# A change to a kernel

A Trainium2 kernel in raw Bass. Each change is traced through the code before it is run; then its result is given, and at the end why.

## The inputs

From the reference program:

~~~python
D_MODEL = 1024
BATCH = 1
SEQ = 256
DEPTH = 2
DEC_BATCH = 1
DEC_SEQ = 256
PAST_LEN = 128
HEAD_DIM = 64
N_Q_HEADS = 8
N_KV_HEADS = 2
Q_PER_KV = N_Q_HEADS // N_KV_HEADS
ATTN_WIDTH = N_Q_HEADS * HEAD_DIM
KV_WIDTH = N_KV_HEADS * HEAD_DIM
WINDOW = 128
ATTN_BLOCK = 128
KEY_SPAN = ATTN_BLOCK + 2 * WINDOW
ROPE_THETA = 10000.0
SSD_HEADS = 16
SSD_HEAD_DIM = 64
SSD_WIDTH = SSD_HEADS * SSD_HEAD_DIM
SSD_GROUPS = 2
SSD_HEADS_PER_GROUP = SSD_HEADS // SSD_GROUPS
SSD_STATE = 128
SSD_CONV = 5
SSD_CHUNK = 128
XBC_WIDTH = SSD_WIDTH + 2 * SSD_GROUPS * SSD_STATE
MIX_WIDTH = ATTN_WIDTH + SSD_WIDTH
IN_PROJ_WIDTH = ATTN_WIDTH + 2 * KV_WIDTH + SSD_WIDTH + XBC_WIDTH + 2 * SSD_HEADS
D_FF = 2816
FFN_CONV = 3
DEEPNORM_ALPHA = (2 * DEPTH) ** 0.25
DEEPNORM_BETA = (8 * DEPTH) ** -0.25
EPS = 1e-5
MASK_VALUE = -1e30
kernel_name = "hymba_style_bidir_ssd_swa_encoder"
_drawn_inputs = setup_inputs
def setup_inputs(seed: int = 0) -> dict:
    key = jax.random.key(seed)
    ks = jax.random.split(key, 24)
    f32 = jnp.float32
    nrm = lambda k, shape: jax.random.normal(k, shape, dtype=f32)
    dt0 = jnp.exp(jax.random.uniform(ks[9], (DEPTH, 2, SSD_HEADS), dtype=f32,
                                     minval=math.log(1e-3), maxval=math.log(1e-1)))
    return {
        "x_prompt": nrm(ks[0], (BATCH, SEQ, D_MODEL)),
        "x_sample": nrm(ks[1], (DEC_BATCH, DEC_SEQ, D_MODEL)),
        "ln_in_g": 1.0 + 0.02 * nrm(ks[2], (D_MODEL,)),
        "ln_in_b": 0.02 * nrm(ks[3], (D_MODEL,)),
        "w_in": nrm(ks[4], (DEPTH, D_MODEL, IN_PROJ_WIDTH)) * D_MODEL ** -0.5,
        "attn_sink": 0.5 * nrm(ks[5], (DEPTH, N_Q_HEADS)),
        "ssd_conv_w": nrm(ks[6], (DEPTH, SSD_CONV, XBC_WIDTH)) * SSD_CONV ** -0.5,
        "ssd_conv_b": 0.02 * nrm(ks[7], (DEPTH, XBC_WIDTH)),
        "ssd_a_log": jnp.log(jax.random.uniform(ks[8], (DEPTH, 2, SSD_HEADS), dtype=f32, minval=1.0, maxval=16.0)),
        "ssd_dt_bias": dt0 + jnp.log(-jnp.expm1(-dt0)),
        "ssd_d": 1.0 + 0.02 * nrm(ks[10], (DEPTH, SSD_HEADS)),
        "ssd_norm_g": 1.0 + 0.02 * nrm(ks[11], (DEPTH, SSD_WIDTH)),
        "w_out": nrm(ks[12], (DEPTH, MIX_WIDTH, D_MODEL)) * (MIX_WIDTH ** -0.5 * DEEPNORM_BETA),
        "ln1_g": 1.0 + 0.02 * nrm(ks[13], (DEPTH, D_MODEL)),
        "ln1_b": 0.02 * nrm(ks[14], (DEPTH, D_MODEL)),
        "w_up": nrm(ks[15], (DEPTH, D_MODEL, 2 * D_FF)) * D_MODEL ** -0.5,
        "ffn_conv_w": nrm(ks[16], (DEPTH, FFN_CONV, D_FF)) * FFN_CONV ** -0.5,
        "ffn_conv_b": 0.02 * nrm(ks[17], (DEPTH, D_FF)),
        "w_down": nrm(ks[18], (DEPTH, D_FF, D_MODEL)) * (D_FF ** -0.5 * DEEPNORM_BETA),
        "ln2_g": 1.0 + 0.02 * nrm(ks[19], (DEPTH, D_MODEL)),
        "ln2_b": 0.02 * nrm(ks[20], (DEPTH, D_MODEL)),
    }
def setup_inputs(seed=0):
    import zlib
    import numpy as np
    out = dict(_drawn_inputs(seed))
    spreads = {}
    factors = {'attn_sink': 8.0,
     'ssd_conv_b': 4.431,
     'ssd_d': 8.0,
     'ssd_norm_g': 6.741,
     'ffn_conv_b': 8.0}
    for name, (base, spread) in spreads.items():
        noise = np.random.default_rng([zlib.crc32(name.encode()), seed]).standard_normal(out[name].shape)
        drawn = base * np.exp(spread * noise) if base else spread * noise
        out[name] = __import__('jax').numpy.asarray(drawn.astype(out[name].dtype))
    for name, factor in factors.items():
        out[name] = (out[name] * factor).astype(out[name].dtype)
    return out
~~~

## The kernel

This version passes the check below. Parts that the changes do not touch are left out, as marked.

~~~python
from contextlib import ExitStack
import numpy as np
import concourse.bass as bass
from concourse import mybir
F32 = mybir.dt.float32
F32R = mybir.dt.float32r
ALU = mybir.AluOpType
ACT = mybir.ActivationFunctionType
AX_X = mybir.AxisListType.X
P = 128
DEPTH, D_MODEL, SEQ, NSEQ = 2, 1024, 256, 2
TOK = NSEQ * SEQ
BLK = 128
NBLK = TOK // BLK
HEAD = 64
QPK = 4
SSD_HEADS, SSD_WIDTH, STATE = 16, 1024, 128
HPG = 8
D_FF = 2816
CT = D_MODEL // P
FT = D_FF // P
ALPHA = (2 * DEPTH) ** 0.25
EPS = 1e-5
MASK = -1e30
SCALE = HEAD ** -0.5
U_DT = 0
U_K, U_V, U_Q = 1, 2, 3
U_CONV = 7
N_CONV = 12
U_Z = U_CONV + N_CONV
U_OUT = 27
N_OUT = 12
U_UP = U_OUT + N_OUT
U_DOWN = U_UP + 2 * FT
UNITS = U_DOWN + FT
RING = 5
AHEAD = RING - 1
LAST = 3
PM = {}
PF = {}
def _columns(table, widths):
    at = 0
    for name, w in widths:
        table[name] = (at, at + w)
        at += w
    return at
PM_W = _columns(PM, [("conv_w", N_CONV * 5), ("conv_b", N_CONV), ("norm_g", CT), ("sink", 8),
                     ("a_log", 32), ("dt_bias", 32), ("d_col", CT)])
PF_W = _columns(PF, [("conv_w", FT * 3), ("conv_b", FT), ("ln1_g", CT), ("ln1_b", CT),
                     ("ln2_g", CT), ("ln2_b", CT)])
CN = {}
CN_W = _columns(CN, [("ident", P), ("eps", 1), ("ln_g", CT), ("ln_b", CT), ("upper", P), ("lower", P), ("after", P),
                     ("before", P), ("cos", SEQ), ("sin", SEQ),
                     ("delta", HPG), ("neg_low", 1), ("is_a", 1), ("is_b", 1), ("a_of", 2), ("b_of", 2), ("cap", P)])
PAIRS = [(g, t) for g in range(2) for t in range(NBLK)]
PRODS = [(i, kind) for i in range(len(PAIRS)) for kind in ("fwd", "bwd", "off")]
CN_HEAD = CN["upper"][0]
ATTN = [(t, m) for t in range(NBLK) for m in range(2)]
A0 = 8
TOP = float(np.finfo(np.float32).max)
def mixer_schedule():
    steps = []
    for n in range(U_OUT):
# ... lines 64 to 69 left out
        if n == 1:
            steps += [("DTT", 0), ("SP", 0)]
        if n == 3:
            steps += [("AA", 0), ("AO", 0), ("SM", 0)]
        if n - 1 == U_V:
            steps += [("VT", 0)]
        if n == U_K:
# ... lines 77 to 79 left out
        a = n - 19
        if a >= 1:
            steps += [("SF", a), ("SE", 3 * a + 2)]
        steps += [("SH" if a >= 0 else "S", n + AHEAD)]
        if 0 <= i < 8:
            steps += [("AX", i)]
        steps += [("F", n)]
        if 0 <= i < 8:
            steps += [("AD", i), ("AN", i)]
        if n == 15:
# ... lines 90 to 102 left out
            steps += [("SILU", n - U_CONV)]
            if n - U_CONV >= 4:
                steps += [("XS", n - U_CONV)]
        if n == 17:
            steps += [("SB", 0), ("SE", 0), ("SC", 0)]
        elif n == 18:
            steps += [("SE", 1), ("SF", 0), ("SE", 2)]
        elif a >= 0:
# ... lines 111 to 114 left out
            steps += [("SW", a), ("SO", a)]
            if a < 7:
                steps += [("SC", a + 1), ("SE", 3 * a + 4)]
            steps += [("SL", n + AHEAD)]
            if a >= 1:
                steps += [("SY", a - 1)]
        if n == 23:
# ... lines 122 to 136 left out
SCHED = mixer_schedule()
FIRST_BANK = 2
PAIR_BANK = (2, 0, 4, 6)
TP_BANKS = ((2, 3, 0, 1), (4, 5, 6, 7))
NORMS = 2 * DEPTH + 1
def unit_bank(n):
    return FIRST_BANK + n if n < 2 else n % 2
def trunk(nc, x_in, units, pm_d, pf_d, cn_d, gb_d, h_d, y_d):
    ctx = ExitStack()
    with ctx:
        def sb(name, shape, dt=F32):
            return ctx.enter_context(nc.sbuf_tensor(name, shape, dt))
        def sem(name):
            return ctx.enter_context(nc.semaphore(name))
        STEP = 2048
# ... lines 152 to 157 left out
        KB = 1024
        ARENA_KB = 106
        arena_h = sb("arena_h", [P, CT * TOK])
        arena = sb("arena", [P, ARENA_KB * KB // 4])
        base_h = nc.sbuf_base - ARENA_KB * KB - CT * TOK * 4
# ... lines 163 to 165 left out
        st = sb("st", [P, NBLK, 4])
# ... lines 167 to 176 left out
        def at(name, kb, shape, dtype=F32, start=None):
            return nc.alloc_sbuf_tensor_at(name, shape, dtype, offset=(base if start is None else start) + int(kb * KB))
        hb = at("hb", 0, [P, NBLK, D_MODEL], start=base_h)
# ... lines 180 to 184 left out
        off_w = at("off_w", 16, [P, 2, NBLK, P], F32R)
# ... lines 186 to 199 left out
        heads = [at(f"heads{t}", kb, [P, HPG, P], F32R) for t, kb in enumerate((20, 24, 34, 38))]
        sp = at("sp", 90, [P, 8, 128])
# ... lines 202 to 210 left out
        hfm = at("hfm", 94, [P, CT, SEQ])
        gb = at("gb", 94, [P, 2, D_MODEL])
        junk = at("junk", 102, [P, D_MODEL])
        y1 = at("y1", 88, [P, D_MODEL])
        std = at("std", 92, [P, TOK])
        uhi = at("uhi", 0, [P, FT, TOK], F32R)
        ulo = at("ulo", 44, [P, FT, TOK], F32R)
# ... lines 218 to 220 left out
        ps = ctx.enter_context(nc.psum_tensor("ps", [P, 8, 512], F32))
        def f(view):
            return view.bitcast(F32)
        def cst(name, lo=0, hi=None):
            a, b = CN[name]
            return cn[:, a + lo:(b if hi is None else a + hi)]
        def pmc(name, lo=0, hi=None):
            a, b = PM[name]
            return pm[:, a + lo:(b if hi is None else a + hi)]
        ident = cst("ident")
        cn_head, cn_loaded, avg_set = sem("cn_head"), sem("cn_loaded"), sem("avg_set")
        x_loaded = [sem(f"x_loaded{t}") for t in range(NBLK)]
        pm_loaded, pf_loaded = sem("pm_loaded"), sem("pf_loaded")
        raw_loaded = [sem(f"raw_loaded{k}") for k in range(RING)]
        unit_hi, unit_split, unit_used = sem("unit_hi"), sem("unit_split"), sem("unit_used")
        y_stored = sem("y_stored")
        link = sem("dve_link")
        dt_copied, dt_abs, dt_exp = sem("dt_copied"), sem("dt_abs"), sem("dt_exp")
        dtx_done, la_done, dt_floor = sem("dtx_done"), sem("la_done"), sem("dt_floor")
        dt_log, ln_done = sem("dt_log"), sem("ln_done")
        own_high, off_high, own_split, off_split = sem("own_high"), sem("off_high"), sem("own_split"), sem("off_split")
        cum_done, own_done, off_done, heads_done = sem("cum_done"), sem("own_done"), sem("off_done"), sem("heads_done")
        ln_zeroed = sem("ln_zeroed")
# ... lines 244 to 257 left out
        acc_done, ln_sum, ln_mu, ln_var = sem("acc_done"), sem("ln_sum"), sem("ln_mu"), sem("ln_var")
        ln_std, ln_rstd, ln_normed = sem("ln_std"), sem("ln_rstd"), sem("ln_normed")
        ln_table, ln_half = sem("ln_table"), sem("ln_half")
        tp_full, fm_even, fm_odd, ln_hi = sem("tp_full"), sem("fm_even"), sem("fm_odd"), sem("ln_hi")
        h_spilled, h_loaded, gb_loaded, affined = sem("h_spilled"), sem("h_loaded"), sem("gb_loaded"), sem("affined")
        y_scaled, y_ready = sem("y_scaled"), sem("y_ready")
        h_low, h_lows = sem("h_low"), sem("h_lows")
        glu_center, glu_taps, glu_silu = sem("glu_center"), sem("glu_taps"), sem("glu_silu")
        glu_done, glu_hi, glu_ready = sem("glu_done"), sem("glu_hi"), sem("glu_ready")
        aux_use, y_use = {}, {}
        aux_free, y_free = [], []
        aux_counted, y_counted = {}, {}
        def take(use, free, counted, key, releases, counts=True):
            use[key] = len(free)
            free.append(releases)
            if counts:
                counted[key] = len(counted) + 1
        n_t = 0
        for what, i in SCHED:
# ... lines 277 to 300 left out
        AUX_N, Y_N = len(aux_counted), len(y_counted)
        def aux_bank(key):
            return 6 + aux_use[key] % 2
        def y_bank(key):
            return 4 + y_use[key] % 2
        def wait_aux_free(eng, L, key):
            n = aux_use[key] - 2
            if n >= 0:
                for s, per, count in aux_free[n]:
                    eng.wait_ge(s, L * per + count)
        def wait_y_free(eng, L, key):
            n = y_use[key] - 2
            if n >= 0:
                for s, per, count in y_free[n]:
                    eng.wait_ge(s, L * per + count)
        def wait_aux_full(eng, L, key):
            eng.wait_ge(aux_full, L * AUX_N + aux_counted[key])
        def wait_y_full(eng, L, key):
            eng.wait_ge(y_full, L * Y_N + y_counted[key])
        def unit(L, n):
            return L * UNITS + n
        def wait_high_low(eng, idx, s, j):
            if j == 0:
                eng.wait_ge(h_low, idx * NSEQ + s + 1)
            else:
                eng.wait_ge(h_lows, (idx * NSEQ + s) * 3 + j)
        def transposed(s, c):
            return ps[:, TP_BANKS[s][c // 2], (c % 2) * SEQ:(c % 2 + 1) * SEQ]
        def pair_of(x, s, j):
            return x[:, 2 * j:2 * j + 2, token_cols(s)]
        def token_cols(s):
            return slice(s * SEQ, (s + 1) * SEQ)
        def norm_columns(idx):
            if idx == 0:
                return cst("ln_g"), cst("ln_b")
            which = "ln1" if idx % 2 else "ln2"
            (g0, g1), (b0, b1) = PF[which + "_g"], PF[which + "_b"]
            return pf[:, g0:g1], pf[:, b0:b1]
        block = ctx.enter_context(nc.Block())
        @block.sync
        def _(sp_eng):
            def load(m):
                if m >= RING:
                    sp_eng.wait_ge(unit_used, m - RING + 1)
                sp_eng.dma_start(raw[:, m % RING, :], units[m]).then_inc(raw_loaded[m % RING], 16)
            def load_gb(idx):
                sp_eng.dma_start(gb[:], gb_d[idx].unsqueeze(0).broadcast_to((P, 2, D_MODEL))).then_inc(gb_loaded, 16)
            for t in range(2):
                sp_eng.dma_start(hb[:, t, :], x_in[t]).then_inc(x_loaded[t], 16)
            sp_eng.dma_start(cn[:, 0:CN_HEAD], cn_d[:, 0:CN_HEAD]).then_inc(cn_head, 16)
            load(0)
            load(1)
            for t in range(2, NBLK):
                sp_eng.dma_start(hb[:, t, :], x_in[t]).then_inc(x_loaded[t], 16)
            sp_eng.dma_start(cn[:, CN_HEAD:CN_W], cn_d[:, CN_HEAD:CN_W]).then_inc(cn_loaded, 16)
            for m in range(2, RING):
                load(m)
            for L in range(DEPTH):
                for n in range(UNITS):
                    if unit(L, n) >= RING:
                        load(unit(L, n))
                    if n == RING + 3:
                        sp_eng.wait_ge(ln_normed, L * 2 * NBLK + NBLK)
                        sp_eng.dma_start(h_d, hb[:]).then_inc(h_spilled, 16)
                    if n == U_OUT + RING + 2:
                        wait_aux_full(sp_eng, L, ("SD", 7))
                        load_gb(2 * L)
                        sp_eng.wait_ge(gated, L * 8 + 8)
                        sp_eng.wait_ge(seg_full, L * 16 + 16)
                        sp_eng.wait_ge(h_spilled, L * 16 + 16)
                        sp_eng.dma_start(ha[:], h_d).then_inc(h_loaded, 16)
                    if n == U_DOWN + RING + 1:
                        wait_high_low(sp_eng, 2 * L + 1, 1, 0)
                        wait_high_low(sp_eng, 2 * L + 1, 1, 3)
                        load_gb(2 * L + 1)
            sp_eng.wait_ge(affined, (NORMS - 1) * 2 * NBLK)
            load_gb(NORMS - 1)
            for t in range(NBLK):
                for half in range(2):
                    cols = slice(half * 512, (half + 1) * 512)
                    sp_eng.wait_ge(y_ready, 2 * t + half + 1)
                    sp_eng.dma_start(y_d[t][:, cols], hb[:, t, cols]).then_inc(y_stored, 16)
            sp_eng.wait_ge(y_stored, NBLK * 2 * 16)
        @block.gpsimd
        def _(pool):
            def lows(idx):
                for s in range(NSEQ):
                    for j in (1, 2, 3):
                        pool.wait_ge(ln_hi, (idx * NSEQ + s) * 4 + j + 1)
                        nc.gpsimd.tensor_tensor(pair_of(hlo, s, j), hfm[:, 2 * j:2 * j + 2, :], f(pair_of(hhi, s, j)),
                                                ALU.subtract).then_inc(h_lows, 1)
            def affine(idx, h):
                pool.wait_ge(gb_loaded, idx * 16 + 16)
                for t in range(NBLK):
                    nc.gpsimd.tensor_tensor(h[:, t, :], h[:, t, :], gb[:, 0, :], ALU.mult).then_inc(affined, 1)
                for t in range(NBLK):
                    pool.wait_ge(affined, idx * 2 * NBLK + t + 1)
                    nc.gpsimd.tensor_tensor(h[:, t, :], h[:, t, :], gb[:, 1, :], ALU.add).then_inc(affined, 1)
            nc.gpsimd.memset(avg[:], 1.0 / D_MODEL).then_inc(avg_set, 1)
            for L in range(DEPTH):
                if L:
                    wait_high_low(pool, 2 * L, 1, 0)
                    wait_high_low(pool, 2 * L, 1, 3)
                pool.dma_start(pm[:], pm_d[L]).then_inc(pm_loaded, 16)
                pool.dma_start(pf[:], pf_d[L]).then_inc(pf_loaded, 16)
                if L == 0:
                    lows(0)
                nc.gpsimd.memset(ln_dt[:, :, :, 1, :], 0.0).then_inc(ln_zeroed, 1)
                nc.gpsimd.memset(la_sides[:, 512:528], 0.0).then_inc(ln_zeroed, 1)
                pool.wait_ge(pm_loaded, L * 16 + 16)
                for what, i in SCHED:
                    if what == "AN":
                        pool.wait_ge(as_den, L * 8 + i + 1)
                        nc.gpsimd.tensor_tensor(sc[i % 2][:], sc[i % 2][:],
                                                ast[:, i % 2, 5, :].unsqueeze(2).broadcast_to((P, QPK, SEQ)),
                                                ALU.mult).then_inc(as_norm, 1)
                    elif what == "XS":
                        if i == 8:
                            pool.wait_ge(cb_done, L * 8 + 8)
                        pool.wait_ge(silu_done, L * N_CONV + i + 1)
                        c = i - 4
                        nc.gpsimd.tensor_tensor(x_d[c // 4][:, c % 4, :], xsc[:, i % 2, :],
                                                pmc("d_col", c, c + 1).broadcast_to((P, TOK)), ALU.mult).then_inc(xd_done, 1)
                    elif what == "MV":
                        if i == 0:
                            pool.wait_ge(cum_done, L + 1)
                            pool.wait_ge(as_full, L * 8 + 8)
                        elif i == 2:
                            wait_y_full(pool, L, ("AP", 6, 1))
                        elif i == 3:
                            wait_aux_full(pool, L, ("AV", 6))
                        nc.gpsimd.tensor_tensor(heads[i][:],
                                                cum_a[:, i * P:(i + 1) * P].unsqueeze(1).broadcast_to((P, HPG, P)),
                                                cst("delta").unsqueeze(2).broadcast_to((P, HPG, P)),
                                                ALU.mult).then_inc(heads_done, 1)
                pool.wait_ge(h_loaded, L * 16 + 16)
                affine(2 * L, ha)
                lows(2 * L + 1)
                pool.wait_ge(tp_full, (2 * L + 2) * NBLK)
                affine(2 * L + 1, hb)
                if L < DEPTH - 1:
                    lows(2 * L + 2)
        @block.scalar
        def _(act):
            A = nc.scalar.activation
            def split(m):
                if m < DEPTH * UNITS:
                    act.wait_ge(raw_loaded[m % RING], (m // RING) * 16 + 16)
                    A(whi[:, m % RING, :], raw[:, m % RING, :], ACT.Copy).then_inc(unit_hi, 1)
            def squares(idx, t):
                act.wait_ge(ln_mu, (idx - 1) * NBLK + t + 1)
                A(junk[:], hb[:, t, :], ACT.Square, bias=st[:, t, 1:2], accum_out=st[:, t, 2:3]).then_inc(ln_var, 1)
                act.wait_ge(ln_var, (idx - 1) * NBLK + t + 1)
                A(st[:, t, 3:4], st[:, t, 2:3], ACT.Sqrt, scale=1.0 / D_MODEL, bias=cst("eps")).then_inc(ln_std, 1)
            def root_first(t):
                act.wait_ge(ln_sum, t + 1)
                A(st[:, t, 3:4], st[:, t, 2:3], ACT.Sqrt, bias=cst("eps")).then_inc(ln_std, 1)
            def wide(idx, s, j):
                gam, bet = norm_columns(idx)
                act.wait_ge(tp_full, idx * NBLK + 2 * s + 2)
                if idx:
                    act.wait_ge(affined, idx * 2 * NBLK)
                if s:
                    wait_high_low(act, idx, 0, j)
                for c in (2 * j, 2 * j + 1):
                    A(hfm[:, c, :], transposed(s, c), ACT.Identity, scale=gam[:, c:c + 1],
                      bias=bet[:, c:c + 1]).then_inc(fm_odd, 1)
            def high(idx, s, j):
                if j % 2:
                    act.wait_ge(fm_odd, (idx * NSEQ + s) * 4 + j + 1)
                else:
                    act.wait_ge(fm_even, (idx * NSEQ + s) * 4 + j + 2)
                A(pair_of(hhi, s, j), hfm[:, 2 * j:2 * j + 2, :], ACT.Copy).then_inc(ln_hi, 1)
            def highs(idx, s):
                wide(idx, s, 1)
                high(idx, s, 0)
                high(idx, s, 1)
                wide(idx, s, 3)
                high(idx, s, 2)
                high(idx, s, 3)
            def layer_norm(idx, first):
                squares(idx, 0)
                squares(idx, 1)
                wide(idx, 0, 1)
                squares(idx, 2)
                high(idx, 0, 0)
                high(idx, 0, 1)
                high(idx, 0, 2)
                squares(idx, 3)
                wide(idx, 0, 3)
                high(idx, 0, 3)
                highs(idx, 1)
                split(first + 2)
                split(first + 3)
            def root_table():
                A(spare[:], cst("eps"), ACT.Sqrt).then_inc(ln_table, 1)
# ... lines 497 to 512 left out
            for L in range(DEPTH):
                act.wait_ge(pm_loaded, L * 16 + 16)
                for what, i in SCHED:
# ... lines 516 to 546 left out
                    elif what == "SILU":
# ... lines 548 to 553 left out
                        dst = bc[:, i, :] if i < 4 else xsc[:, i % 2, :]
                        A(dst, cv[:, i % 2, :], ACT.Tanh, scale=0.5).then_inc(conv_tanh, 1)
                    elif what == "SP":
                        act.wait_ge(dt_abs, L + 1)
                        A(sp[:, 2, :], sp[:, 1, :], ACT.Exp, scale=-1.0).then_inc(dt_exp, 1)
                        A(neg_a[:], pmc("a_log"), ACT.Exp).then_inc(dt_exp, 1)
                        act.wait_ge(dt_floor, L + 1)
                        A(sp[:, 2, :], sp[:, 4, :], ACT.Ln).then_inc(dt_log, 1)
                    elif what == "SM":
                        wait_aux_full(act, L, ("AA", 0))
                        A(own_hi[:], ps[:, aux_bank(("AA", 0)), :], ACT.Copy).then_inc(own_high, 1)
                        wait_aux_full(act, L, ("AO", 0))
                        for d in range(2):
# ... lines 567 to 645 left out
                if L < DEPTH - 1:
                    layer_norm(2 * L + 2, unit(L, UNITS))
                else:
                    for t in range(NBLK):
                        squares(2 * L + 2, t)
        @block.tensor
        def _(pe):
            mm = nc.tensor.matmul
            def three(out, slot, cols, xhi, xlo, start, stop):
                mm(out, whi[:, slot, cols], xhi, start=start, stop=False)
                mm(out, whi[:, slot, cols], xlo, start=False, stop=False)
                return mm(out, wlo[:, slot, cols], xhi, start=False, stop=stop)
            def by_columns(slot, bank):
                for c in range(CT):
                    last = three(ps[:, bank, :], slot, slice(c * P, (c + 1) * P), hhi[:, c, :], hlo[:, c, :],
                                 c == 0, c == CT - 1)
                last.then_inc(unit_used, 1)
            def keep_warm(n, bank):
                for _ in range(n):
                    mm(ps[:, bank, 0:P], avg[:], avg[:], start=True, stop=True)
            def first_units(idx, used):
                order = [(c, k) for k in range(2) for c in range(4)] + [(c, k) for c in range(4, CT) for k in range(2)]
                pe.wait_ge(unit_split, used + 1)
                for s in range(NSEQ):
                    for c, k in order:
# ... lines 671 to 676 left out
                                     hhi[:, c, token_cols(s)], hlo[:, c, token_cols(s)], c == 0, c == CT - 1)
                        if s and c == CT - 1:
                            last.then_inc(unit_used, 1)
                        if s == 0 and (c, k) == ((1, 1) if idx else (5, 1)):
                            transposes(idx, 2)
                        if s == 0 and (c, k) == ((3, 1) if idx else (7, 1)):
                            transposes(idx, 3)
                        if idx == 0 and s == 0 and (c, k) == (7, 1):
                            keep_warm(5, TP_BANKS[0][2])
            def transposes(idx, t):
                s = t // 2
                pe.wait_ge(ln_normed, idx * NBLK + t + 1)
                pe.wait_ge(ln_sum, idx * NBLK + 2 * s + 2)
                for c in range(CT):
                    last = nc.tensor.transpose(transposed(s, c)[:, (t % 2) * BLK:(t % 2 + 1) * BLK],
                                               hb[:, t, c * P:(c + 1) * P], ident)
                last.then_inc(tp_full, 1)
            def three_rows(bank, slot, xhi, xlo, start, stop):
                t, half = divmod(bank, 2)
                rows, cols = slice(t * BLK, (t + 1) * BLK), slice(half * 512, (half + 1) * 512)
                mm(ps[:, bank, :], xhi[:, rows], whi[:, slot, cols], start=start, stop=False)
                mm(ps[:, bank, :], xlo[:, rows], whi[:, slot, cols], start=False, stop=False)
                return mm(ps[:, bank, :], xhi[:, rows], wlo[:, slot, cols], start=False, stop=stop)
            def by_rows(slot, xhi, xlo, start=False, before=None, banks=range(8), ends=True):
                for b in banks:
                    if before and b in before:
                        pe.wait_ge(*before[b])
                    last = three_rows(b, slot, xhi, xlo, start, False)
                if ends:
                    last.then_inc(unit_used, 1)
# ... lines 707 to 719 left out
            def final_units(units3):
                for t in range(NBLK):
                    for half in range(2):
                        for j, (slot, xhi, xlo) in enumerate(units3):
                            last = three_rows(2 * t + half, slot, xhi, xlo, False, j == LAST - 1)
                        if half or t == NBLK - 1:
                            last.then_inc(acc_done, 1)
# ... lines 727 to 732 left out
            for L in range(DEPTH):
                for what, i in SCHED:
# ... lines 735 to 852 left out
                    elif what == "SF":
                        g, t = PAIRS[i]
                        if i == 0:
                            pe.wait_ge(off_done, L * 4 + 4)
                        pe.wait_ge(exp_done, L * 24 + 3 * i + 1)
                        d = 1 - t % 2
                        rows = slice(d * 64, d * 64 + 64)
                        for n in range(2):
                            last = mm(ps[:, 2 + 2 * (i % 2) + n, :], off_w[rows, g, t ^ 1, :],
                                      heads[t][rows, 4 * n:4 * n + 4, :].rearrange("p h q -> p (h q)"), start=True, stop=True)
                        last.then_inc(seg_full, 1)
                    elif what == "SD":
                        g, t = PAIRS[i]
# ... lines 866 to 951 left out
        def _(dve):
            V = nc.vector
            def split(m):
                if m < DEPTH * UNITS:
                    dve.wait_ge(unit_hi, m + 1)
                    V.tensor_tensor(wlo[:, m % RING, :], raw[:, m % RING, :], f(whi[:, m % RING, :]),
                                    ALU.subtract).then_inc(unit_split, 1)
            def sums(idx, t, last_unit=0):
                if t < NBLK - 1:
                    dve.wait_ge(acc_done, (idx - 1) * (NBLK - 1) + t + 1)
                else:
                    dve.wait_ge(unit_used, last_unit)
                dve.wait_ge(affined, (idx - 1) * 2 * NBLK + NBLK + t + 1)
                h = ha if idx % 2 else hb
                V.scalar_tensor_tensor(out=hb[:, t, :].rearrange("p (b n) -> p b n", b=2),
                                       in0=h[:, t, :].rearrange("p (b n) -> p b n", b=2), scalar=ALPHA,
                                       in1=ps[:, 2 * t:2 * t + 2, :], op0=ALU.mult, op1=ALU.add,
                                       accum_out=st[:, t, 0:1]).then_inc(ln_sum, 1)
                dve.wait_ge(ln_sum, idx * NBLK + t + 1)
                V.tensor_scalar(st[:, t, 1:2], st[:, t, 0:1], -1.0 / D_MODEL, None, ALU.mult).then_inc(ln_mu, 1)
            def moments(t):
                dve.wait_ge(x_loaded[t], 16)
                for half in range(2):
                    V.bn_stats(moms[:, t, half, :], hb[:, t, half * 512:(half + 1) * 512]).then_inc(ln_half, 1)
                dve.wait_ge(ln_half, 2 * t + 2)
                V.bn_aggr(st[:, t, 1:3], moms[:, t, :, :]).then_inc(ln_sum, 1)
            def normed_first(t):
                rstd(0, t)
                dve.wait_ge(ln_rstd, t + 1)
                V.tensor_scalar(hb[:, t, :], hb[:, t, :], st[:, t, 1:2], st[:, t, 3:4], ALU.subtract, ALU.mult).then_inc(ln_normed, 1)
            def rstd(idx, t):
                dve.wait_ge(ln_std, idx * NBLK + t + 1)
                V.reciprocal(st[:, t, 3:4], st[:, t, 3:4]).then_inc(ln_rstd, 1)
            def normed(idx, t):
                rstd(idx, t)
                dve.wait_ge(ln_rstd, idx * NBLK + t + 1)
                V.tensor_scalar(hb[:, t, :], hb[:, t, :], st[:, t, 1:2], st[:, t, 3:4], ALU.add, ALU.mult).then_inc(ln_normed, 1)
            def affine(idx, s, j):
                gam, bet = norm_columns(idx)
                dve.wait_ge(tp_full, idx * NBLK + 2 * s + 2)
                if idx:
                    dve.wait_ge(affined, idx * 2 * NBLK)
                if s:
                    wait_high_low(dve, idx, 0, j)
                for c in (2 * j, 2 * j + 1):
                    V.tensor_scalar(hfm[:, c, :], transposed(s, c), gam[:, c:c + 1], bet[:, c:c + 1],
                                    ALU.mult, ALU.add).then_inc(fm_even, 1)
            def low(idx, s, j):
                dve.wait_ge(ln_hi, (idx * NSEQ + s) * 4 + j + 1)
                V.tensor_tensor(pair_of(hlo, s, j), hfm[:, 2 * j:2 * j + 2, :], f(pair_of(hhi, s, j)),
                                ALU.subtract).then_inc(h_low, 1)
            def layer_norm(idx, first):
                for t in range(2):
                    sums(idx, t)
                    normed(idx, t)
                sums(idx, 2)
                affine(idx, 0, 0)
                affine(idx, 0, 2)
                low(idx, 0, 0)
                sums(idx, 3, first)
                normed(idx, 2)
                normed(idx, 3)
                affine(idx, 1, 0)
                affine(idx, 1, 2)
                low(idx, 1, 0)
                split(first + 2)
                split(first + 3)
            moments(0)
            moments(1)
# ... lines 1021 to 1024 left out
            affine(0, 0, 0)
            affine(0, 0, 2)
            low(0, 0, 0)
            split(1)
            moments(2)
            moments(3)
            normed_first(2)
            normed_first(3)
            affine(0, 1, 0)
            affine(0, 1, 2)
            low(0, 1, 0)
            split(2)
            split(3)
            count = [0]
            def chain(ins):
                count[0] += 1
                ins.then_inc(link, 1)
                dve.wait_ge(link, count[0])
            for L in range(DEPTH):
                dve.wait_ge(pm_loaded, L * 16 + 16)
                for what, i in SCHED:
# ... lines 1046 to 1075 left out
                    elif what == "SP":
# ... lines 1077 to 1102 left out
                            V.tensor_scalar(sides[:, :, side, :].rearrange("p (n r) h -> p n r h", r=2),
                                            U2.rearrange("p (n h) -> p n h", h=16).unsqueeze(2).broadcast_to((P, 8, 2, 16)),
                                            1.0 - 2 * side, None, ALU.mult).then_inc(la_done, 1)
                        dve.wait_ge(dt_log, L + 1)
                        V.tensor_tensor(ln_dt[:, :, :, 0, :],
                                        E_.rearrange("p (n h) -> p n h", h=16).unsqueeze(2).broadcast_to((P, 8, 2, 16)),
                                        X.rearrange("p (n h) -> p n h", h=16).unsqueeze(2).broadcast_to((P, 8, 2, 16)),
                                        ALU.min).then_inc(ln_done, 1)
                    elif what == "SM":
                        dve.wait_ge(own_high, L + 1)
# ... lines 1113 to 1123 left out
                        for j in range(2):
                            V.tensor_scalar(own_w[:, j, :, :].rearrange("p t s -> p (t s)"), f(own_z[:]), cst("b_of", j, j + 1),
                                            cst("a_of", j, j + 1), ALU.mult, ALU.add).then_inc(own_done, 1)
                        dve.wait_ge(off_split, L * 2 + 2)
                        for d in range(2):
                            rows = slice(d * 64, d * 64 + 64)
                            for g in range(2):
                                dst = off_w[rows, g, :, :].rearrange("p (a b) s -> p a b s", b=2)[:, :, d, :]
# ... lines 1132 to 1259 left out
                for t in range(NBLK):
# ... lines 1261 to 1271 left out
                        V.tensor_scalar(st[:, t, 1:2], st[:, t, 0:1], st[:, t, 2:3], -1.0 / D_MODEL, ALU.add,
                                        ALU.mult).then_inc(ln_mu, 1)
                    dve.wait_ge(ln_mu, (idx - 1) * NBLK + t + 1)
                    V.scalar_tensor_tensor(out=y1[:], in0=hb[:, t, :], scalar=st[:, t, 1:2], in1=gb[:, 0, :],
                                           op0=ALU.add, op1=ALU.mult).then_inc(y_scaled, 1)
                    rstd(idx, t)
                    dve.wait_ge(ln_rstd, idx * NBLK + t + 1)
                    dve.wait_ge(y_scaled, t + 1)
                    for half in range(2):
                        cols = slice(half * 512, (half + 1) * 512)
                        V.scalar_tensor_tensor(out=hb[:, t, cols], in0=y1[:, cols], scalar=st[:, t, 3:4], in1=gb[:, 1, cols],
                                               op0=ALU.mult, op1=ALU.add).then_inc(y_ready, 1)
def constants():
    k = np.arange(P)[:, None]
    q = np.arange(P)[None, :]
    freq = np.float32(10000.0) ** (-np.arange(0, HEAD, 2, dtype=np.float32) / np.float32(HEAD))
    ang = np.arange(SEQ, dtype=np.float32)[None, :] * freq[np.arange(P) % (HEAD // 2)][:, None]
    row = np.arange(P)
    sign = np.where(row % HEAD < HEAD // 2, np.float32(-1), np.float32(1))[:, None]
    is_a = (row // 16) % 2 == 1
    own = ((row // HPG) % 2)[:, None] == np.arange(2)[None, :]
    return {
        "delta": (row % HPG)[:, None] == np.arange(HPG)[None, :], "neg_low": np.where(row % 64 >= 32, -1.0, 0.0)[:, None],
        "is_a": is_a[:, None], "is_b": ~is_a[:, None], "a_of": own & is_a[:, None], "b_of": own & ~is_a[:, None],
        "cap": np.where(q <= k, np.float32(TOP), np.float32(MASK)), "ident": np.eye(P), "upper": q >= k, "lower": q <= k,
        "after": k > q, "before": k < q, "cos": np.cos(ang), "sin": sign * np.sin(ang),
        "eps": np.full((P, 1), EPS),
    }
# ... lines 1300 to 1302 left out
    def by_columns(w):
        n = w.shape[1] // P
        return w.reshape(CT, P, n, P).transpose(2, 1, 0, 3).reshape(n, P, D_MODEL)
    def channels(v):
        return v.reshape(-1, P).T
    def everywhere(v):
        return np.broadcast_to(v.reshape(1, -1), (P, v.size))
    x = np.concatenate([x_prompt.reshape(SEQ, D_MODEL), x_sample.reshape(SEQ, D_MODEL)])
    gb = np.stack([np.stack([ln_in_g, ln_in_b])] + [np.stack(v) for i in range(DEPTH)
                   for v in ((ln1_g[i], ln1_b[i]), (ln2_g[i], ln2_b[i]))])
# ... lines 1313 to 1347 left out
def kernel(**inputs):
# ... lines 1349 to 1352 left out
    for name, a in lay_out(**{k: np.asarray(v) for k, v in inputs.items()}).items():
        a = np.ascontiguousarray(a)
        arrays[f"in_{name}"] = a
        args.append(nc.dram_tensor(f"in_{name}", a.shape, mybir.dt.from_np(a.dtype), kind="ExternalInput").ap())
    h_d = nc.dram_tensor("h_kept", (P, NBLK, D_MODEL), F32, kind="Internal").ap()
    y_d = nc.dram_tensor("out_y", (NBLK, P, D_MODEL), F32, kind="ExternalOutput").ap()
# ... lines 1359 to 1363 left out
~~~

## The check

Each version is built for the chip and then run in the instruction-level simulator with its race detector on. The run must end, and the outputs must be finite and agree with the reference within bounds. A version can fail by a data race, a semaphore race, a deadlock, NaN or inf, wrong values, a read of memory that it has not written, or a refusal by the build. The simulator fills memory that was never written with NaN and refuses most reads of bytes that still belong to an earlier tile.

## Change 1, to the kernel above

~~~diff
--- before.py
+++ after.py
@@ -70,6 +70,8 @@
         if n == 1:
             steps += [("DTT", 0), ("SP", 0)]
         if n == 3:
+            steps += [("SP2", 0)]
+        if n == 5:
             steps += [("AA", 0), ("AO", 0), ("SM", 0)]
         if n - 1 == U_V:
             steps += [("VT", 0)]
@@ -80,9 +82,9 @@
         a = n - 19
         if a >= 1:
             steps += [("SF", a), ("SE", 3 * a + 2)]
-        steps += [("SH" if a >= 0 else "S", n + AHEAD)]
         if 0 <= i < 8:
             steps += [("AX", i)]
+        steps += [("SH" if n >= U_CONV else "S", n + AHEAD)]
         steps += [("F", n)]
         if 0 <= i < 8:
             steps += [("AD", i), ("AN", i)]
@@ -103,6 +105,7 @@
             steps += [("SILU", n - U_CONV)]
             if n - U_CONV >= 4:
                 steps += [("XS", n - U_CONV)]
+            steps += [("SL", n + AHEAD)]
         if n == 17:
             steps += [("SB", 0), ("SE", 0), ("SC", 0)]
         elif n == 18:
@@ -115,7 +118,8 @@
             steps += [("SW", a), ("SO", a)]
             if a < 7:
                 steps += [("SC", a + 1), ("SE", 3 * a + 4)]
-            steps += [("SL", n + AHEAD)]
+            if n >= U_Z:
+                steps += [("SL", n + AHEAD)]
             if a >= 1:
                 steps += [("SY", a - 1)]
         if n == 23:
@@ -211,7 +215,7 @@
         hfm = at("hfm", 94, [P, CT, SEQ])
         gb = at("gb", 94, [P, 2, D_MODEL])
         junk = at("junk", 102, [P, D_MODEL])
-        y1 = at("y1", 88, [P, D_MODEL])
+        y1 = [at("y1_0", 88, [P, D_MODEL]), at("y1_1", 84, [P, D_MODEL])]
         std = at("std", 92, [P, TOK])
         uhi = at("uhi", 0, [P, FT, TOK], F32R)
         ulo = at("ulo", 44, [P, FT, TOK], F32R)
@@ -230,6 +234,7 @@
         ident = cst("ident")
         cn_head, cn_loaded, avg_set = sem("cn_head"), sem("cn_loaded"), sem("avg_set")
         x_loaded = [sem(f"x_loaded{t}") for t in range(NBLK)]
+        x_left = [sem(f"x_left{t}") for t in range(2)]
         pm_loaded, pf_loaded = sem("pm_loaded"), sem("pf_loaded")
         raw_loaded = [sem(f"raw_loaded{k}") for k in range(RING)]
         unit_hi, unit_split, unit_used = sem("unit_hi"), sem("unit_split"), sem("unit_used")
@@ -237,7 +242,7 @@
         link = sem("dve_link")
         dt_copied, dt_abs, dt_exp = sem("dt_copied"), sem("dt_abs"), sem("dt_exp")
         dtx_done, la_done, dt_floor = sem("dtx_done"), sem("la_done"), sem("dt_floor")
-        dt_log, ln_done = sem("dt_log"), sem("ln_done")
+        dt_log, ln_done, off_zeroed = sem("dt_log"), sem("ln_done"), sem("off_zeroed")
         own_high, off_high, own_split, off_split = sem("own_high"), sem("off_high"), sem("own_split"), sem("off_split")
         cum_done, own_done, off_done, heads_done = sem("cum_done"), sem("own_done"), sem("off_done"), sem("heads_done")
         ln_zeroed = sem("ln_zeroed")
@@ -262,6 +267,7 @@
         h_spilled, h_loaded, gb_loaded, affined = sem("h_spilled"), sem("h_loaded"), sem("gb_loaded"), sem("affined")
         y_scaled, y_ready = sem("y_scaled"), sem("y_ready")
         h_low, h_lows = sem("h_low"), sem("h_lows")
+        y_normed, y_shifted = sem("y_normed"), sem("y_shifted")
         glu_center, glu_taps, glu_silu = sem("glu_center"), sem("glu_taps"), sem("glu_silu")
         glu_done, glu_hi, glu_ready = sem("glu_done"), sem("glu_hi"), sem("glu_ready")
         aux_use, y_use = {}, {}
@@ -320,10 +326,10 @@
         def unit(L, n):
             return L * UNITS + n
         def wait_high_low(eng, idx, s, j):
-            if j == 0:
-                eng.wait_ge(h_low, idx * NSEQ + s + 1)
+            if j < 2:
+                eng.wait_ge(h_low, (idx * NSEQ + s) * 2 + j + 1)
             else:
-                eng.wait_ge(h_lows, (idx * NSEQ + s) * 3 + j)
+                eng.wait_ge(h_lows, (idx * NSEQ + s) * 2 + j - 1)
         def transposed(s, c):
             return ps[:, TP_BANKS[s][c // 2], (c % 2) * SEQ:(c % 2 + 1) * SEQ]
         def pair_of(x, s, j):
@@ -346,7 +352,9 @@
             def load_gb(idx):
                 sp_eng.dma_start(gb[:], gb_d[idx].unsqueeze(0).broadcast_to((P, 2, D_MODEL))).then_inc(gb_loaded, 16)
             for t in range(2):
-                sp_eng.dma_start(hb[:, t, :], x_in[t]).then_inc(x_loaded[t], 16)
+                for half in range(2):
+                    cols = slice(half * 512, (half + 1) * 512)
+                    sp_eng.dma_start(hb[:, t, cols], x_in[t][:, cols]).then_inc((x_left if half == 0 else x_loaded)[t], 16)
             sp_eng.dma_start(cn[:, 0:CN_HEAD], cn_d[:, 0:CN_HEAD]).then_inc(cn_head, 16)
             load(0)
             load(1)
@@ -357,35 +365,38 @@
                 load(m)
             for L in range(DEPTH):
                 for n in range(UNITS):
-                    if unit(L, n) >= RING:
-                        load(unit(L, n))
-                    if n == RING + 3:
-                        sp_eng.wait_ge(ln_normed, L * 2 * NBLK + NBLK)
-                        sp_eng.dma_start(h_d, hb[:]).then_inc(h_spilled, 16)
-                    if n == U_OUT + RING + 2:
+                    if n == U_OUT + RING:
                         wait_aux_full(sp_eng, L, ("SD", 7))
                         load_gb(2 * L)
                         sp_eng.wait_ge(gated, L * 8 + 8)
                         sp_eng.wait_ge(seg_full, L * 16 + 16)
                         sp_eng.wait_ge(h_spilled, L * 16 + 16)
                         sp_eng.dma_start(ha[:], h_d).then_inc(h_loaded, 16)
+                    if unit(L, n) >= RING:
+                        load(unit(L, n))
+                    if n == RING + 3:
+                        sp_eng.wait_ge(ln_normed, L * 2 * NBLK + NBLK)
+                        sp_eng.dma_start(h_d, hb[:]).then_inc(h_spilled, 16)
                     if n == U_DOWN + RING + 1:
-                        wait_high_low(sp_eng, 2 * L + 1, 1, 0)
+                        wait_high_low(sp_eng, 2 * L + 1, 1, 1)
                         wait_high_low(sp_eng, 2 * L + 1, 1, 3)
                         load_gb(2 * L + 1)
             sp_eng.wait_ge(affined, (NORMS - 1) * 2 * NBLK)
             load_gb(NORMS - 1)
-            for t in range(NBLK):
+            for t in range(2):
+                sp_eng.wait_ge(y_shifted, t + 1)
+                sp_eng.dma_start(y_d[t], hb[:, t, :]).then_inc(y_stored, 16)
+            for t in range(2, NBLK):
                 for half in range(2):
                     cols = slice(half * 512, (half + 1) * 512)
-                    sp_eng.wait_ge(y_ready, 2 * t + half + 1)
+                    sp_eng.wait_ge(y_ready, 2 * (t - 2) + half + 1)
                     sp_eng.dma_start(y_d[t][:, cols], hb[:, t, cols]).then_inc(y_stored, 16)
-            sp_eng.wait_ge(y_stored, NBLK * 2 * 16)
+            sp_eng.wait_ge(y_stored, 6 * 16)
         @block.gpsimd
         def _(pool):
             def lows(idx):
                 for s in range(NSEQ):
-                    for j in (1, 2, 3):
+                    for j in (2, 3):
                         pool.wait_ge(ln_hi, (idx * NSEQ + s) * 4 + j + 1)
                         nc.gpsimd.tensor_tensor(pair_of(hlo, s, j), hfm[:, 2 * j:2 * j + 2, :], f(pair_of(hhi, s, j)),
                                                 ALU.subtract).then_inc(h_lows, 1)
@@ -399,7 +410,7 @@
             nc.gpsimd.memset(avg[:], 1.0 / D_MODEL).then_inc(avg_set, 1)
             for L in range(DEPTH):
                 if L:
-                    wait_high_low(pool, 2 * L, 1, 0)
+                    wait_high_low(pool, 2 * L, 1, 1)
                     wait_high_low(pool, 2 * L, 1, 3)
                 pool.dma_start(pm[:], pm_d[L]).then_inc(pm_loaded, 16)
                 pool.dma_start(pf[:], pf_d[L]).then_inc(pf_loaded, 16)
@@ -407,6 +418,7 @@
                     lows(0)
                 nc.gpsimd.memset(ln_dt[:, :, :, 1, :], 0.0).then_inc(ln_zeroed, 1)
                 nc.gpsimd.memset(la_sides[:, 512:528], 0.0).then_inc(ln_zeroed, 1)
+                nc.gpsimd.memset(f(off_w[:]), 0.0).then_inc(off_zeroed, 1)
                 pool.wait_ge(pm_loaded, L * 16 + 16)
                 for what, i in SCHED:
                     if what == "AN":
@@ -440,6 +452,10 @@
                 affine(2 * L + 1, hb)
                 if L < DEPTH - 1:
                     lows(2 * L + 2)
+            pool.wait_ge(gb_loaded, (NORMS - 1) * 16 + 16)
+            for t in range(2):
+                pool.wait_ge(y_normed, t + 1)
+                nc.gpsimd.tensor_tensor(hb[:, t, :], hb[:, t, :], gb[:, 1, :], ALU.add).then_inc(y_shifted, 1)
         @block.scalar
         def _(act):
             A = nc.scalar.activation
@@ -557,6 +573,7 @@
                         act.wait_ge(dt_abs, L + 1)
                         A(sp[:, 2, :], sp[:, 1, :], ACT.Exp, scale=-1.0).then_inc(dt_exp, 1)
                         A(neg_a[:], pmc("a_log"), ACT.Exp).then_inc(dt_exp, 1)
+                    elif what == "SP2":
                         act.wait_ge(dt_floor, L + 1)
                         A(sp[:, 2, :], sp[:, 4, :], ACT.Ln).then_inc(dt_log, 1)
                     elif what == "SM":
@@ -646,8 +663,13 @@
                 if L < DEPTH - 1:
                     layer_norm(2 * L + 2, unit(L, UNITS))
                 else:
+                    idx = 2 * L + 2
                     for t in range(NBLK):
-                        squares(2 * L + 2, t)
+                        squares(idx, t)
+                        if t < 2:
+                            act.wait_ge(ln_rstd, idx * NBLK + t + 1)
+                            act.wait_ge(y_scaled, t + 1)
+                            A(hb[:, t, :], y1[t][:], ACT.Copy, scale=st[:, t, 3:4]).then_inc(y_normed, 1)
         @block.tensor
         def _(pe):
             mm = nc.tensor.matmul
@@ -677,12 +699,10 @@
                                      hhi[:, c, token_cols(s)], hlo[:, c, token_cols(s)], c == 0, c == CT - 1)
                         if s and c == CT - 1:
                             last.then_inc(unit_used, 1)
-                        if s == 0 and (c, k) == ((1, 1) if idx else (5, 1)):
+                        if s == 0 and (c, k) == ((1, 1) if idx else (4, 1)):
                             transposes(idx, 2)
-                        if s == 0 and (c, k) == ((3, 1) if idx else (7, 1)):
+                        if s == 0 and (c, k) == ((3, 1) if idx else (5, 1)):
                             transposes(idx, 3)
-                        if idx == 0 and s == 0 and (c, k) == (7, 1):
-                            keep_warm(5, TP_BANKS[0][2])
             def transposes(idx, t):
                 s = t // 2
                 pe.wait_ge(ln_normed, idx * NBLK + t + 1)
@@ -855,11 +875,9 @@
                         if i == 0:
                             pe.wait_ge(off_done, L * 4 + 4)
                         pe.wait_ge(exp_done, L * 24 + 3 * i + 1)
-                        d = 1 - t % 2
-                        rows = slice(d * 64, d * 64 + 64)
                         for n in range(2):
-                            last = mm(ps[:, 2 + 2 * (i % 2) + n, :], off_w[rows, g, t ^ 1, :],
-                                      heads[t][rows, 4 * n:4 * n + 4, :].rearrange("p h q -> p (h q)"), start=True, stop=True)
+                            last = mm(ps[:, 2 + 2 * (i % 2) + n, :], off_w[:, g, t ^ 1, :],
+                                      heads[t][:, 4 * n:4 * n + 4, :].rearrange("p h q -> p (h q)"), start=True, stop=True)
                         last.then_inc(seg_full, 1)
                     elif what == "SD":
                         g, t = PAIRS[i]
@@ -970,8 +988,8 @@
                 dve.wait_ge(ln_sum, idx * NBLK + t + 1)
                 V.tensor_scalar(st[:, t, 1:2], st[:, t, 0:1], -1.0 / D_MODEL, None, ALU.mult).then_inc(ln_mu, 1)
             def moments(t):
-                dve.wait_ge(x_loaded[t], 16)
                 for half in range(2):
+                    dve.wait_ge((x_left if half == 0 and t < 2 else x_loaded)[t], 16)
                     V.bn_stats(moms[:, t, half, :], hb[:, t, half * 512:(half + 1) * 512]).then_inc(ln_half, 1)
                 dve.wait_ge(ln_half, 2 * t + 2)
                 V.bn_aggr(st[:, t, 1:3], moms[:, t, :, :]).then_inc(ln_sum, 1)
@@ -1008,12 +1026,14 @@
                 affine(idx, 0, 0)
                 affine(idx, 0, 2)
                 low(idx, 0, 0)
+                low(idx, 0, 1)
                 sums(idx, 3, first)
                 normed(idx, 2)
                 normed(idx, 3)
                 affine(idx, 1, 0)
                 affine(idx, 1, 2)
                 low(idx, 1, 0)
+                low(idx, 1, 1)
                 split(first + 2)
                 split(first + 3)
             moments(0)
@@ -1025,6 +1045,7 @@
             affine(0, 0, 0)
             affine(0, 0, 2)
             low(0, 0, 0)
+            low(0, 0, 1)
             split(1)
             moments(2)
             moments(3)
@@ -1033,6 +1054,7 @@
             affine(0, 1, 0)
             affine(0, 1, 2)
             low(0, 1, 0)
+            low(0, 1, 1)
             split(2)
             split(3)
             count = [0]
@@ -1103,6 +1125,8 @@
                             V.tensor_scalar(sides[:, :, side, :].rearrange("p (n r) h -> p n r h", r=2),
                                             U2.rearrange("p (n h) -> p n h", h=16).unsqueeze(2).broadcast_to((P, 8, 2, 16)),
                                             1.0 - 2 * side, None, ALU.mult).then_inc(la_done, 1)
+                    elif what == "SP2":
+                        X, E_ = sp[:, 0, :], sp[:, 2, :]
                         dve.wait_ge(dt_log, L + 1)
                         V.tensor_tensor(ln_dt[:, :, :, 0, :],
                                         E_.rearrange("p (n h) -> p n h", h=16).unsqueeze(2).broadcast_to((P, 8, 2, 16)),
@@ -1125,6 +1149,7 @@
                             V.tensor_scalar(own_w[:, j, :, :].rearrange("p t s -> p (t s)"), f(own_z[:]), cst("b_of", j, j + 1),
                                             cst("a_of", j, j + 1), ALU.mult, ALU.add).then_inc(own_done, 1)
                         dve.wait_ge(off_split, L * 2 + 2)
+                        dve.wait_ge(off_zeroed, L + 1)
                         for d in range(2):
                             rows = slice(d * 64, d * 64 + 64)
                             for g in range(2):
@@ -1272,14 +1297,16 @@
                         V.tensor_scalar(st[:, t, 1:2], st[:, t, 0:1], st[:, t, 2:3], -1.0 / D_MODEL, ALU.add,
                                         ALU.mult).then_inc(ln_mu, 1)
                     dve.wait_ge(ln_mu, (idx - 1) * NBLK + t + 1)
-                    V.scalar_tensor_tensor(out=y1[:], in0=hb[:, t, :], scalar=st[:, t, 1:2], in1=gb[:, 0, :],
+                    V.scalar_tensor_tensor(out=y1[t % 2][:], in0=hb[:, t, :], scalar=st[:, t, 1:2], in1=gb[:, 0, :],
                                            op0=ALU.add, op1=ALU.mult).then_inc(y_scaled, 1)
                     rstd(idx, t)
+                    if t < 2:
+                        continue
                     dve.wait_ge(ln_rstd, idx * NBLK + t + 1)
                     dve.wait_ge(y_scaled, t + 1)
                     for half in range(2):
                         cols = slice(half * 512, (half + 1) * 512)
-                        V.scalar_tensor_tensor(out=hb[:, t, cols], in0=y1[:, cols], scalar=st[:, t, 3:4], in1=gb[:, 1, cols],
+                        V.scalar_tensor_tensor(out=hb[:, t, cols], in0=y1[t % 2][:, cols], scalar=st[:, t, 3:4], in1=gb[:, 1, cols],
                                                op0=ALU.mult, op1=ALU.add).then_inc(y_ready, 1)
 def constants():
     k = np.arange(P)[:, None]
~~~

### Trace

1. The hunks, in order.
 - Schedule: "SP2" at n == 3; "AA", "AO", "SM" move to n == 5; "AX" now precedes "SH"/"S", and "SH" starts at n >= U_CONV; "SL" is added after "XS" and guarded by n >= U_Z further down.
 - Buffers: `y1` becomes a list, at 88 KB and at 84 KB of the arena.
 - Semaphores: `x_left`, `off_zeroed`, `y_normed`, `y_shifted`.
 - `wait_high_low`: h_low counts two per sequence, h_lows two.
 - Sync: x tiles 0 and 1 load in halves; the `gb`/`ha` reload moves to n == U_OUT + RING, before `load`; the final stores are reshaped, with total 6*16.
 - Pool: `lows` does j = 2, 3; memset of `off_w`; a final add for t < 2.
 - Scalar: "SP" is split; the final norm gains a scaled Copy from `y1[t]` to `hb`.
 - PE: transposes at idx 0 move earlier, `keep_warm` goes, "SF" contracts over 128 rows.
 - DVE: `moments` waits by half, `low(...,1)` is added, "SP2" is added, a wait on `off_zeroed`, the final loop writes `y1[t % 2]` and skips t < 2.

2. Schedule moves. Lines of `mixer_schedule` are left out, so the meaning of "S", "SH" and "SL" is only partly visible. On ACT, "SP2" waits `dt_floor` and increments `dt_log`; on DVE, "SP2" waits `dt_log`. The producer of `dt_floor` belongs to DVE's "SP" at n == 1, ahead of both. `E_` and `X` are redefined in the new branch, so no name dangles. No cycle appears in the printed part.

3. `wait_high_low`. DVE issues low(idx,0,0), low(idx,0,1), low(idx,1,0), low(idx,1,1), so h_low after (idx,s,j) is (idx*2+s)*2+j+1: for idx 0 that is 1, 2, 3, 4, and the last, idx 3, s 1, j 1, is 16. Pool's j = 2, 3 give (idx*2+s)*2+j-1: 1, 2, 3, 4. Both formulas match. Could low(idx,0,1) block? It waits ln_hi at (idx*2)*4+2, which ACT's `layer_norm` raises after squares(2); squares(2) needs sums(idx,2), issued by DVE earlier. For idx 0 the ACT order is left out.

4. Waits that replaced j = 0 with j = 1: h_low at j = 1 on the same DVE queue includes j = 0, and h_lows at j = 3 includes j = 2. Pool and sync still wait for all low parts, sync before reusing `hfm` bytes.

5. x halves. For t < 2 `moments` waits `x_left[t]` 16 before half 0 and `x_loaded[t]` 16 before half 1. Each semaphore carries one DMA, so a full 16 means landed, as the Trainium skill's DMA page states. For t = 2, 3 both halves wait `x_loaded[t]`. `normed_first` follows both on DVE.

6. Reload move. U_OUT + RING = 32. Before loading unit 32, sync waits SD 7, `gated` 8, `seg_full` 16 and `h_spilled`. Units up to 31 are already requested, and the mixer covers n < 27 with AHEAD 4, up to 30. Does any of those waits need unit 32? The visible lines name none. The spill at n = 8 precedes it. The waits protecting `ha` and `gb` travel with the DMAs.

7. `off_w` zeroing. Its extent is 2*4*128*4 = 4096 bytes, at 16 to 20 KB. The DVE copies wait `off_zeroed` at L+1, one increment per layer. For L = 1 the bytes belong to `uhi` f = 8, 9; Pool first waits h_low of (2,1,1), which follows sums(2,3) and its `unit_used` wait, so PE has finished the down units. "SF" now reads all 128 rows: the other half is zero, and `heads` is written in full over all partitions by MV. Zero times finite adds nothing. Other neighbours at 16 KB during the mixer are in lines left out. The F32 view of an F32R buffer is a plain memory write on Pool; the Trainium skill does not say of any builder rule there.

8. PE transposes at idx 0. transposes(0,2) waits ln_normed 3 and ln_sum 4. Those come from DVE moments and normed_first, after low(0,0,1), none of which waits on the first units. Banks 4 to 7 serve sequence 1. `keep_warm` carried no wait or increment in its call.

9. Final stores. t = 0, 1 give one DMA each, t = 2, 3 two each: 6*16 = 96. `y_ready` now counts 1 to 4 for 2*(t-2)+half+1. `y_shifted` is raised by Pool after `y_normed`; ACT raises that after waiting `ln_rstd` and `y_scaled` t+1. `hb[t]` is read by squares on ACT and by DVE's y1 write, both ordered before the Copy. `gb[:, 1, :]` is waited at (NORMS-1)*16+16. Legal on each engine; no PSUM operand on Pool.

10. Reuse of `y1` by t = 2 and 3. DVE writes y1[0] at t = 2 while ACT may still read it for t = 0. What orders them? `y1[2 % 2]` is written after ln_mu 2 on DVE's own queue, with no wait on `y_normed`. However, a wait before it can include ACT, though not ln_std of t = 2, which comes after, in `rstd(idx, 2)`. DVE at t = 1 passes `rstd(idx, 1)`, which waits ln_std of t = 1; on ACT that Sqrt comes after the Copy of t = 0 in a strict FIFO. So t = 2 is covered through t = 1's root. For t = 3, `rstd(idx, 2)` waits the Sqrt of t = 2, after the Copy of t = 1. Covered as well, by the engine's FIFO completion.

11. Where does y1_1 lie? `at("y1_1", 84, [P, D_MODEL])` is 4096 bytes: 84 to 88 KB. `at("ulo", 44, [P, FT, TOK], F32R)` is 22*512*4 = 45056 bytes = 44 KB, so 44 to 88 KB, same base. Each f takes 2 KB, so y1_1 covers exactly `ulo[:, 20:22, :]`. The old y1 at 88 KB began just past it. Is `ulo` dead when y1[1] is first written?

12. Reader: `final_units` runs t = 0..3, and for each t, half and j calls `three_rows(2 * t + half, slot, xhi, xlo, ...)`, which reads `xlo[:, rows]` with rows t*128 to t*128+127. LAST = 3 deferred units; the call's lines are left out, but three trailing down units are f = 19, 20, 21, and D_FF's `uhi`/`ulo` are the operands of the down units. For t = 2, PE reads ulo[:, 20, 256:384], bytes 84 KB+1024 to 84 KB+1535, and f = 21 likewise at 86 KB; t = 3 reads the next 512 bytes.

13. Writer: DVE at t = 1 writes y1[1] after `ln_mu`, which follows `sums(idx, 1)` with `acc_done` at (idx-1)*3+2. `final_units` gives `acc_done` after half 1 of t = 0 and of t = 1, so that wait is met before any t = 2 matmul. Other printed waits on that path are `affined`, `ln_sum`, `ln_mu`, `ln_std` of t = 0: none comes from PE after t = 1. The first part of the final loop is left out, but its t < 3 waits, by the printed `sums`, are per block. So nothing orders the DVE write against PE's reads for t = 2 and 3. PE has 36 matmuls of 512 columns left, while DVE needs a few operations, so the overlap is also likely in time, and would corrupt blocks 2 and 3.

14. Weighing. The unordered write of y1[1] over `ulo[:, 20:22]` against the last down-projection matmuls occurs on every schedule; the race detector meets it before values are compared. Lesser doubts are the hidden ACT order at idx 0 and the hidden neighbours of `off_w`. The forecast is a data race.

Verdict before the run: it fails with a data race (chance of passing: 8 in 100).

### Result

The version failed with a data race.

~~~text
RaceCondition: Single-core race (core 0)
WRITE(y1_1_98) without proper synchronization with prior op READ(ulo_101) which is PE instruction #6184, but this WRITE is only synchronized with PE instructions through #6170.
Prior Instruction I-9352 :  PE Matmult out=[dt.float32@ps_set+2560:[[4096, 128], [1, 512]]] in=[dt.float32r@whi_set+3584:[[5120, 128], [1, 512]], dt.float32r@ulo_101_set+10496:[[11264, 128], [1, 128]]] start_tensor_calc=False stop_tensor_calc=False tile_size=(128, 128) tile_position=(0, 0) 
Current Instruction I-11518 : DVE TensorScalarPtr wait:S[ln_mu]>=14 out=[dt.float32@y1_1_98_set:[[1024, 128], [1, 1024]]] in=[dt.float32@hb_50_set+1024:[[4096, 128], [1, 1024]], dt.float32@st_set+5:[[16, 128], [1, 1]], dt.float32@gb_95_set:[[2048, 128], [1, 1024]]] op0=AluOpType.add reverse0=False op1=AluOpType.mult reverse1=False apply_transpose=False is_tensor_scalar_addr=False is_scalar_tensor_tensor=True is_tensor_tensor_scan=False negate_second_output=False  update:S[y_scaled]++1
~~~

## Trying a fix

Step 13, with the layout of steps 11 and 12, found it. I-11518 is DVE's y_scaled write at t = 1 into y1_1; its ln_mu wait of 14 is 3*4+2. PE #6184, I-9352, still reads ulo[:, 20, 256:384], since 10496 = 20*512+256; PE is synchronized through #6170 only.

~~~diff
--- before.py
+++ after.py
@@ -216,5 +216,5 @@
         gb = at("gb", 94, [P, 2, D_MODEL])
         junk = at("junk", 102, [P, D_MODEL])
-        y1 = [at("y1_0", 88, [P, D_MODEL]), at("y1_1", 84, [P, D_MODEL])]
+        y1_0 = at("y1_0", 88, [P, D_MODEL])
         std = at("std", 92, [P, TOK])
         uhi = at("uhi", 0, [P, FT, TOK], F32R)
@@ -224,4 +224,5 @@
         guf = at("guf", 92, [P, TOK])
         ps = ctx.enter_context(nc.psum_tensor("ps", [P, 8, 512], F32))
+        y1 = [y1_0[:], raw[:, 0, :]]
         def f(view):
             return view.bitcast(F32)
@@ -670,5 +671,5 @@
                             act.wait_ge(ln_rstd, idx * NBLK + t + 1)
                             act.wait_ge(y_scaled, t + 1)
-                            A(hb[:, t, :], y1[t][:], ACT.Copy, scale=st[:, t, 3:4]).then_inc(y_normed, 1)
+                            A(hb[:, t, :], y1[t], ACT.Copy, scale=st[:, t, 3:4]).then_inc(y_normed, 1)
         @block.tensor
         def _(pe):
@@ -1298,5 +1299,5 @@
                                         ALU.mult).then_inc(ln_mu, 1)
                     dve.wait_ge(ln_mu, (idx - 1) * NBLK + t + 1)
-                    V.scalar_tensor_tensor(out=y1[t % 2][:], in0=hb[:, t, :], scalar=st[:, t, 1:2], in1=gb[:, 0, :],
+                    V.scalar_tensor_tensor(out=y1[t % 2], in0=hb[:, t, :], scalar=st[:, t, 1:2], in1=gb[:, 0, :],
                                            op0=ALU.add, op1=ALU.mult).then_inc(y_scaled, 1)
                     rstd(idx, t)
~~~

The second buffer becomes raw slot 0. Its last load is unit 205; DVE's split follows ACT's through unit_hi, and both precede the final writes. No space is added, and both buffers stay. Risks are raw's left-out declaration, likely F32 and 1024 wide as split implies, and a fault hidden in the tail: reuse at t = 2 and 3, or the Pool add. Those orders recount correctly, so passing is likely. Chance of passing: 88 in 100.

The patched version passed the check.

The run confirms that the reported race is gone and that no other fault shows in the simulator; it settles nothing about a chip. The patch cures the fault: both `y1` buffers and the early `acc_done` stay, and no wait is added. The forecast's `raw` "likely F32 and 1024 wide" was a guess at a left-out declaration, and the `raw` splits of the last units also stand in left-out lines; the build and the detector accepted both.

## Why change 1 failed

A wait orders a write only after what its semaphore has counted and what precedes that: here `acc_done` counts finished blocks, while `ulo` is read until the last one. The code and the message's #6170 give this. Before the change, `y1` at 88 KB began where `ulo` ended. A chip could give wrong values in block 2 or 3 (not run): the Trainium skill's architecture page says that engines run in parallel unless semaphores order them.

The trace in hindsight. Steps 11 to 13 decided it, and they hold. Step 12 inferred the three deferred units, since the call is left out; the message confirms slice 20 for one of them. Counting nine matmuls per half after #6170 puts #6184 in the second half of block 2, as `ps` element 2560, bank 5, also shows.

Steps 2, 3, 6 and 7 left doubts on unprinted lines. The patched version keeps everything else of the change and passes, which settles those in the simulator only: the schedule moves, the added `low` calls, the earlier reload, the `off_w` memset and the `y1` reuse of step 10 raise nothing there.

To carry over. When a scratch buffer is added at a fixed offset in a shared arena, compute its byte range against each neighbour and check that the writer's waits cover the neighbour's last reader, not only the block being finished.
